# A change to a kernel

A Trainium2 kernel in Tile. Each change is traced through the code before it is run; then its result is given, and at the end why.

## The inputs

From the reference program:

~~~python
D_MODEL = 1024
BATCH = 1
SEQ = 256
DEPTH = 2
N_A = (DEPTH + 1) // 2
N_B = DEPTH // 2
HEAD_DIM = 64
A_GROUPS = 3
A_HEADS_PER_GROUP = 5
A_HEADS = A_GROUPS * A_HEADS_PER_GROUP
A_WIDTH = A_HEADS * HEAD_DIM
DILATED_PATTERNS = ((128, 1), (512, 4), (2048, 16))
QUERY_BLOCK = 128
ROT_DIM = HEAD_DIM // 4
ROPE_THETA = 500000.0
NEG_INF = -1e30
CHUNK = 128
GMLP_HALF = 2 * D_MODEL
GMLP_GROUPS = 8
N_EXPERT_GROUPS = 4
EXPERTS_PER_GROUP = 4
N_EXPERTS = N_EXPERT_GROUPS * EXPERTS_PER_GROUP
TOP_K_INNER = 2
D_EXPERT = 256
EPS = 1e-6
kernel_name = "hybrid_dilated_attn_gmlp_hmoe_encoder"
_drawn_inputs = setup_inputs
def setup_inputs(seed: int = 0) -> dict:
    key = jax.random.key(seed)
    ks = jax.random.split(key, 24)
    f32 = jnp.float32
    def nrm(k, shape, fan_in, s=1.0):
        return jax.random.normal(k, shape, f32) * (s * fan_in ** -0.5)
    def gain(k, shape):
        return 1.0 + 0.02 * jax.random.normal(k, shape, f32)
    D = D_MODEL
    return {
        "x": jax.random.normal(ks[0], (BATCH, SEQ, D), f32),
        "c": jax.random.normal(ks[1], (BATCH, D), f32),
        "norm_mix": gain(ks[2], (DEPTH, D)),
        "norm_ffn": gain(ks[3], (DEPTH, D)),
        "w_ada": nrm(ks[4], (DEPTH, D, 6 * D), D, 0.5),
        "b_ada": 0.01 * jax.random.normal(ks[5], (DEPTH, 6 * D), f32),
        "a_w_qkv": nrm(ks[6], (N_A, D, 3 * A_WIDTH), D),
        "a_w_o": nrm(ks[7], (N_A, A_WIDTH, D), A_WIDTH),
        "b_w_in": nrm(ks[8], (N_B, D, 2 * GMLP_HALF), D),
        "b_v_gain": gain(ks[9], (N_B, GMLP_HALF)),
        "b_w_s": nrm(ks[10], (N_B, GMLP_GROUPS, CHUNK, CHUNK), CHUNK),
        "b_b_s": 1.0 + 0.01 * jax.random.normal(ks[11], (N_B, GMLP_GROUPS, CHUNK), f32),
        "b_w_o": nrm(ks[12], (N_B, GMLP_HALF, D), GMLP_HALF),
        "r_w_group": nrm(ks[13], (DEPTH, D, N_EXPERT_GROUPS), D),
        "r_b_group": 0.01 * jax.random.normal(ks[14], (DEPTH, N_EXPERT_GROUPS), f32),
        "r_w_expert": nrm(ks[15], (DEPTH, N_EXPERT_GROUPS, D, EXPERTS_PER_GROUP), D),
        "r_b_expert": 0.01 * jax.random.normal(ks[16], (DEPTH, N_EXPERT_GROUPS, EXPERTS_PER_GROUP), f32),
        "e_w_gate": nrm(ks[17], (DEPTH, N_EXPERTS, D, D_EXPERT), D),
        "e_w_up": nrm(ks[18], (DEPTH, N_EXPERTS, D, D_EXPERT), D),
        "e_w_down": nrm(ks[19], (DEPTH, N_EXPERTS, D_EXPERT, D), D_EXPERT),
        "final_norm": gain(ks[20], (D,)),
    }
def setup_inputs(seed=0):
    import zlib
    import numpy as np
    out = dict(_drawn_inputs(seed))
    spreads = {}
    factors = {'norm_mix': 4.728,
     'norm_ffn': 3.771,
     'b_ada': 2.864,
     'b_v_gain': 8.0,
     'b_b_s': 8.0,
     'r_b_group': 5.013,
     'r_b_expert': 8.0,
     'final_norm': 2.951}
    for name, (base, spread) in spreads.items():
        noise = np.random.default_rng([zlib.crc32(name.encode()), seed]).standard_normal(out[name].shape)
        drawn = base * np.exp(spread * noise) if base else spread * noise
        out[name] = __import__('jax').numpy.asarray(drawn.astype(out[name].dtype))
    for name, factor in factors.items():
        out[name] = (out[name] * factor).astype(out[name].dtype)
    return out
~~~

## The kernel

This version passes the check below. Parts that the changes do not touch are left out, as marked.

~~~python
from contextlib import ExitStack
import concourse.bass as bass
import concourse.tile as tile
from concourse import mybir
from concourse._compat import with_exitstack
F32 = mybir.dt.float32
F32R = mybir.dt.float32r
BF16 = mybir.dt.bfloat16
I32 = mybir.dt.int32
U32 = mybir.dt.uint32
AF = mybir.ActivationFunctionType
OP = mybir.AluOpType
AX = mybir.AxisListType
PSUM = bass.MemoryType.PSUM
P = 128
D = 1024
T = 256
DC = D // P
NB = T // P
NH = 15
HD = 64
NE = 16
CAP = 64
NEG = -1e30
EPS = 1e-6
POS = (0, 2, 1)
W8, W4, K1 = 16, 8, 10
C_ID, C_TRI, C_IOTA, C_I4, C_COS, C_SIN, C_FOLD, C_N = 0, 128, 256, 320, 324, 340, 356, 388
K_B, K_NORM, K_VG, K_N = 0, 96, 128, 144
@with_exitstack
def encoder(ctx: ExitStack, tc: tile.TileContext, a: dict, out: bass.AP, dbg=None):
    nc = tc.nc
    ctx.enter_context(tc.manual_schedule())
    const = ctx.enter_context(tc.tile_pool(name="const", bufs=1))
    w8 = ctx.enter_context(tc.tile_pool(name="w8", bufs=W8))
    w4 = ctx.enter_context(tc.tile_pool(name="w4", bufs=W4))
    k1 = ctx.enter_context(tc.tile_pool(name="k1", bufs=K1))
    sm = ctx.enter_context(tc.tile_pool(name="sm", bufs=3))
    ps = ctx.enter_context(tc.tile_pool(name="ps", bufs=1, space=PSUM))
    def big(name, shape=(P, 2048), dt=F32):
        return w8.tile(list(shape), dt, name=name, tag="w8")
    def mid(name, shape=(P, D), dt=F32):
        return w4.tile(list(shape), dt, name=name, tag="w4")
    def small(name, shape=(P, T), dt=F32):
        return k1.tile(list(shape), dt, name=name, tag="k1")
    def warm(n):
        p = bank("warm")
        for _ in range(n):
            mm(p, zeros[:, 0:P], zeros, start=True, stop=True)
    def load(name, src, shape=(P, 2048)):
        t = big(name, shape)
        nc.sync.dma_start(t, src)
        return t
    def bank(name, shape=(P, 512)):
        return ps.tile(list(shape), F32, name=name, tag="b", bufs=4)
    def bank2(name, shape=(P, 1024)):
        return ps.tile(list(shape), F32, name=name, tag="s", bufs=2)
    mm = nc.tensor.matmul
    V, S, G = nc.vector, nc.scalar, nc.gpsimd
    def rows(src, n):
        return bass.AP(tensor=src.tensor, offset=src.offset, ap=[[0, P], [1, n]])
    X = [const.tile([P, D], F32, name=f"X{b}") for b in range(NB)]
    cact = const.tile([P, D], F32, name="cact")
    cst = const.tile([P, C_N], F32, name="cst")
# ... lines 65 to 68 left out
    cols = const.tile([P, K_N], F32, name="cols")
    nc.scalar.dma_start(cols, a["cols"])
    bp1 = const.tile([P, 96], F32, name="bp1")
    wr = const.tile([P, 2, DC, 32], F32, name="wr")
    rb = const.tile([P, 40], F32, name="rb")
    ident = cst[:, C_ID:C_ID + P]
    iota = cst[:, C_IOTA:C_IOTA + CAP]
    iota4 = cst[:, C_I4:C_I4 + 4]
    junk = const.tile([P, D], BF16, name="junk")
    nhalf = const.tile([P, 1], F32, name="nhalf")
    G.memset(nhalf, -0.5)
    tri = const.tile([P, P], BF16, name="tri")
    G.tensor_copy(tri, cst[:, C_TRI:C_TRI + P])
    ones = const.tile([P, P], BF16, name="ones")
    G.memset(ones, 1.0)
    zeros = const.tile([P, 512], BF16, name="zeros")
    G.memset(zeros, 0.0)
    LG = const.tile([P, NB, 8], F32, name="LG")
    G.memset(LG, NEG)
    LS = const.tile([P, NB, 8], F32, name="LS")
    G.memset(LS, NEG)
    modc = [const.tile([P, 48], F32, name=f"modc{l}") for l in range(2)]
    GS = {}
    ada_next = [0]
    gt = {}
    def ada_cols(l, i):
        if i < 8:
            return (i, 8 + i)
        if i < 12:
            return (16 + 2 * (i - 8), 17 + 2 * (i - 8))
        if i < 20:
            return (24 + i - 12, 32 + i - 12)
        return (40 + 2 * (i - 20), 41 + 2 * (i - 20))
    def gains(l, f, j0, j1):
        if (l, f) not in GS:
            GS[l, f] = (const.tile([P, DC], F32, name=f"G{l}{f}"), const.tile([P, DC], F32, name=f"B{l}{f}"))
        g, b = GS[l, f]
        sh, sc = (24, 32) if f else (0, 8)
        kb = K_B + 48 * l
        kn = K_NORM + 16 * l + 8 * f
        for j in [slice(j0, j1)]:
            o = lambda base: slice(base + j0, base + j1)
            V.tensor_tensor(g[:, j], modc[l][:, o(sc)], bp1[:, o(48 * l + sc)], op=OP.add)
            V.tensor_tensor(g[:, j], g[:, j], cols[:, o(kn)], op=OP.mult)
            V.tensor_tensor(b[:, j], modc[l][:, o(sh)], cols[:, o(kb + sh)], op=OP.add)
    def row_gate(l, f):
        c0 = 40 if f else 16
        col = sm.tile([P, DC], F32, name="gcol")
        V.tensor_tensor(col, modc[l][:, c0:c0 + 8], cols[:, K_B + 48 * l + c0:K_B + 48 * l + c0 + 8], op=OP.add)
        g = const.tile([P, D], F32, name=f"gt{l}{f}", tag="gt", bufs=2)
        for h in range(2):
            p = bank("pgt", (P, 4, P))
            for j in range(4):
                nc.tensor.transpose(p[:, j, :], col[:, 4 * h + j:4 * h + j + 1].to_broadcast([P, P]), ident)
            S.activation(g[:, h * 512:(h + 1) * 512], p.rearrange("p a b -> p (a b)"), AF.Copy)
        gt[l, f] = g
    def ada(n):
        for _ in range(n):
            if ada_next[0] >= 48:
                return
            l, i = divmod(ada_next[0], 24)
            ada_next[0] += 1
            ada_tile(l, i, load("wada", a["w_ada"][l, i]))
            if i == 7 and l > 0:
                gains(l, 0, 0, 8)
            elif i == 19:
                gains(l, 1, 0, 8)
    def ada_tile(l, i, w):
        for h, c in enumerate(ada_cols(l, i)):
            V.scalar_tensor_tensor(junk, w[:, h * D:(h + 1) * D], 1.0, cact, op0=OP.mult, op1=OP.mult,
                                   accum_out=modc[l][:, c:c + 1])
    def rstd_of(src, b):
        ss = sm.tile([P, 2], F32, name="ss")
        S.activation(junk, src, AF.Square, scale=1.0 / 32.0, accum_out=ss[:, 0:1])
        V.tensor_scalar_add(ss[:, 1:2], ss[:, 0:1], EPS)
        r = sm.tile([P, 1], F32, name="rstd")
        G.tensor_tensor(r, ss[:, 1:2], nhalf, op=OP.pow)
        return r
    def transpose_rows(xn, b, evac):
        for h in range(2):
            p = bank("ptr", (P, 4, P))
            for j in range(4):
                nc.tensor.transpose(p[:, j, :], xn[:, (4 * h + j) * P:(4 * h + j + 1) * P], ident)
            evac(b, h, p)
    def split(w, n, eng, m=P):
        hi, lo = mid("whi", dt=F32R), mid("wlo", dt=F32R)
        S.activation(hi[:m, :n], w, AF.Copy)
        eng.tensor_tensor(lo[:m, :n], w, hi[:m, :n].bitcast(F32), op=OP.subtract)
        return hi, lo
    def residual(y, g, b):
        t = mid("rt")
        for n in range(2):
            sl = slice(n * 512, (n + 1) * 512)
            V.tensor_tensor(t[:, sl], y[:, sl], g[:, sl], op=OP.mult)
            (V if n else G).tensor_tensor(X[b][:, sl], X[b][:, sl], t[:, sl], op=OP.add)
    RT = {}
    def router_prep(l):
        g, bb = GS[l, 1]
        wg = const.tile([P, DC, 32], F32, name="wg", tag="wg", bufs=1)
        V.tensor_tensor(wg, wr[:, l], g[:, :, None].to_broadcast([P, DC, 32]), op=OP.mult)
        p = bank("plb", (P, 20))
        for k in range(DC):
            mm(p, bb[:, k:k + 1].to_broadcast([P, P]), wr[:, l, k, 0:20], start=(k == 0), stop=(k == 7))
        lb = sm.tile([P, 20], F32, name="lb", bufs=1)
        V.tensor_tensor(lb, p, rb[:, 20 * l:20 * l + 20], op=OP.add)
        RT[l] = (wg, lb)
    def three(x, w):
        return ((x[0], w[0]), (x[0], w[1]), (x[1], w[0]))
    def attention():
# ... lines 178 to 183 left out
        def evac(b, h, p):
            o = xnT[:, 4 * h:4 * h + 4, b * P:(b + 1) * P]
            if h:
                V.tensor_copy(o, p)
            else:
                S.activation(o, p, AF.Copy)
# ... lines 190 to 195 left out
        def acc(b, n):
            return pq[b, n][:, :480] if n < 2 else pk[b][:, (n - 2) * 512:(n - 2) * 512 + 480]
        def project(o, j, w):
            for b in range(NB):
                for i, (x_, w_) in enumerate(three(hx, w)):
                    for n in range(2):
                        mm(o(b, n), x_[:, j, b * P:(b + 1) * P], w_[:, n * 480:(n + 1) * 480],
                           start=(j == 0 and i == 0), stop=(j == 7 and i == 2))
# ... lines 204 to 219 left out
        QK = [big("QK", (P, 30, HD)) for b in range(NB)]
# ... lines 221 to 229 left out
        VV = big("VV", (P, NB, 960))
        QT = [big("QT", (P, 8, T)) for _ in range(2)]
        def rope(b):
            r1, r2 = QK[b][:, :, 0:8], QK[b][:, :, 8:16]
            cos = cst[:, None, C_COS + 8 * b:C_COS + 8 * b + 8].to_broadcast([P, 30, 8])
            sin = cst[:, None, C_SIN + 8 * b:C_SIN + 8 * b + 8].to_broadcast([P, 30, 8])
            t = mid("rope", (P, 4, 30, 8))
            V.tensor_tensor(t[:, 0], r1, cos, op=OP.mult)
            V.tensor_tensor(t[:, 1], r2, sin, op=OP.mult)
            V.tensor_tensor(t[:, 2], r2, cos, op=OP.mult)
            V.tensor_tensor(t[:, 3], r1, sin, op=OP.mult)
            V.tensor_tensor(r1, t[:, 0], t[:, 1], op=OP.subtract)
            V.tensor_tensor(r2, t[:, 2], t[:, 3], op=OP.add)
        def turn_qk(b, u):
            p = bank2("pT", (P, 8, P))
            for c in range(8):
                w = P if c < 7 else HD
                src = QK[b].rearrange("p h d -> p (h d)")[:, u * 960 + c * P:u * 960 + c * P + w]
                nc.tensor.transpose(p[:w, c, :], src, ident)
            sl = slice(b * P, (b + 1) * P)
            S.activation(QT[u][:, 0:7, sl], p[:, 0:7, :], AF.Copy)
            V.tensor_copy(QT[u][:HD, 7, sl], p[:HD, 7, :])
# ... lines 252 to 275 left out
        def score(s):
            h, qb = divmod(s, 2)
            p = bank2("pS")
            for g in range(3):
                i = 3 * h + g
                r = slice((i % 2) * HD, (i % 2) * HD + HD)
                mm(p[:, POS[g] * T:(POS[g] + 1) * T], QT[0][r, i // 2, qb * P:(qb + 1) * P], QT[1][r, i // 2, :],
                   start=True, stop=True)
            return p
        def soften(s, p):
            e = mid("prob", (P, 768))
            mn = sm.tile([P, 1], F32, name="mn")
            V.tensor_tensor_reduce(e, p[:, :768], mask[:, s % 2, :], -0.125, -NEG, OP.add, OP.min, mn)
            tot[s] = sm.tile([P, 1], F32, name="tot")
            S.activation(e, e, AF.Exp, bias=mn, scale=-1.0, accum_out=tot[s])
            prob[s] = e
        def normalise(s):
            ri = sm.tile([P, 1], F32, name="ri")
            V.reciprocal(ri, tot.pop(s))
            V.tensor_scalar_mul(prob[s], prob[s], ri)
        def turn(s):
            h, qb = divmod(s, 2)
            if qb == 0:
                PT[h] = big("PT", (P, 6, T))
            e = prob.pop(s)
            for u in range(2):
                p = bank("pP", (P, 3, P))
                for c in range(3):
                    k = (3 * u + c) * P
                    nc.tensor.transpose(p[:, c, :], e[:, k:k + P], ident)
                S.activation(PT[h][:, 3 * u:3 * u + 3, qb * P:(qb + 1) * P], p, AF.Copy)
# ... lines 307 to 321 left out
        def load_wo(i):
            if i < 3:
                wo[i] = load("wo", a["w_o"][2 * i * P:(2 * i + 2) * P, :].rearrange("(k p) d -> p k d", p=P), (P, 2, D))
            else:
                wo[i] = big("wo", (P, 2, D))
                nc.sync.dma_start(wo[i][:, 0, :], a["w_o"][6 * P:7 * P, :])
                nc.sync.dma_start(wo[i][:HD, 1, :], a["w_o"][7 * P:7 * P + HD, :])
        def split_wo(c):
            m = P if c < 7 else HD
            return split(wo[c // 2][:m, c % 2, :], D, G, m)
# ... lines 332 to 362 left out
        for b in range(NB):
            for c in (6, 7):
                proj_out(y, b, ox, ws[c], c, P if c < 7 else HD, False, c == 7)
            residual(y[b], gt[0, 0], b)
    def proj_out(y, b, x, w, c, m, first, last):
        for i, (x_, w_) in enumerate(three(x, w)):
            for n in range(2):
                mm(y[b][:, n * 512:(n + 1) * 512], x_[:m, c, b * P:(b + 1) * P], w_[:m, n * 512:(n + 1) * 512],
                   start=(first and i == 0), stop=(last and i == 2))
    def gating():
        g, bb = GS[1, 0]
        hx = (big("hhi", (P, DC, T), F32R), big("hlo", (P, DC, T), F32R))
        rs = [rstd_of(X[b], b) for b in range(NB)]
        xn = [mid("xn") for b in range(NB)]
        for b in range(NB):
            V.tensor_scalar_mul(xn[b], X[b], rs[b])
        def evac(b, h, p):
            t = mid("hk", (P, 4, P))
            for j in range(4):
                k = 4 * h + j
                if j % 2:
                    S.activation(t[:, j, :], p[:, j, :], AF.Identity, bias=bb[:, k:k + 1], scale=g[:, k:k + 1])
                else:
                    V.tensor_scalar(t[:, j, :], p[:, j, :], g[:, k:k + 1], bb[:, k:k + 1],
                                    op0=OP.mult, op1=OP.add)
            o = hx[0][:, 4 * h:4 * h + 4, b * P:(b + 1) * P]
            S.activation(o, t, AF.Copy)
            V.tensor_tensor(hx[1][:, 4 * h:4 * h + 4, b * P:(b + 1) * P], t, o.bitcast(F32), op=OP.subtract)
        for b in range(NB):
            transpose_rows(xn[b], b, evac)
        win, ws = {}, {}
        def fetch(i):
            if i < 32:
                t = i // 2
                if i % 2 == 0:
                    win[t] = load("win", a["w_in"][t])
                ws[i] = split(win[t][:, (i % 2) * D:(i % 2 + 1) * D], D, G)
                if i % 2:
                    del win[t]
        wo, wos = {}, {}
        def fetch_o(c):
            if c < 16:
                if c % 2 == 0:
                    wo[c // 2] = load("bwo", a["b_wo"][c // 2], (P, 2, D))
                wos[c] = split(wo[c // 2][:, c % 2, :], D, G)
        vv = [big("vv") for b in range(NB)]
        st = [sm.tile([P, 4, 6], F32, name="bst") for b in range(NB)]
        fetch(0)
        fetch(1)
        for n in range(4):
            pv = [bank("pvv") for b in range(NB)]
            for q in range(4):
                i = 4 * n + q
                fetch(i + 2)
                w = ws.pop(i)
                for b in range(NB):
                    for k in range(2):
                        kc = 2 * q + k
                        for u, (x_, w_) in enumerate(three(hx, w)):
                            mm(pv[b], x_[:, kc, b * P:(b + 1) * P], w_[:, k * 512:(k + 1) * 512],
                               start=(kc == 0 and u == 0), stop=(kc == 7 and u == 2))
            for b in range(NB):
                S.activation(vv[b][:, n * 512:(n + 1) * 512], pv[b], AF.Gelu)
                V.bn_stats(st[b][:, n, :], vv[b][:, n * 512:(n + 1) * 512])
            ada(2)
        for b in range(NB):
            mv = sm.tile([P, 2], F32, name="bmv")
            V.bn_aggr(mv, st[b].rearrange("p a b -> p (a b)"))
            r = sm.tile([P, 2], F32, name="lrs")
            V.tensor_scalar_add(r[:, 0:1], mv[:, 1:2], EPS)
            G.tensor_tensor(r[:, 1:2], r[:, 0:1], nhalf, op=OP.pow)
            V.tensor_scalar(vv[b], vv[b], mv[:, 0:1], r[:, 1:2], op0=OP.subtract, op1=OP.mult)
        wb = big("wb", (P, 2, 8, P))
        wsb, bsb = wb[:, 0], wb[:, 1]
        nc.sync.dma_start(wsb, a["w_s"])
        nc.sync.dma_start(bsb, rows(a["b_s"], D))
        gx = ([big("ghi", (P, 8, T), F32R) for _ in range(2)], [big("glo", (P, 8, T), F32R) for _ in range(2)])
        uT = {}
        def gate_chunk(c):
            p = bank("pvs", (P, T))
            for b in range(NB):
                mm(p[:, b * P:(b + 1) * P], vv[b][:, c * P:(c + 1) * P], wsb[:, c // 2, :], start=True, stop=True)
            t = small("gch", (P, NB, P))
            V.scalar_tensor_tensor(t, p.rearrange("p (b q) -> p b q", b=NB), cols[:, K_VG + c:K_VG + c + 1],
                                   bsb[:, c // 2:c // 2 + 1, :].to_broadcast([P, NB, P]), op0=OP.mult, op1=OP.add)
            tf = t.rearrange("p b q -> p (b q)")
            V.tensor_tensor(tf, tf, uT[c // 4][:, c % 4, :], op=OP.mult)
            hi = gx[0][c // 8][:, c % 8, :]
            S.activation(hi, tf, AF.Copy)
            V.tensor_tensor(gx[1][c // 8][:, c % 8, :], tf, hi.bitcast(F32), op=OP.subtract)
        for n in range(4):
            pu = [bank("pu", (P, 2, T)) for _ in range(2)]
            for q in range(4):
                i = 16 + 4 * n + q
# ... lines 457 to 460 left out
                for k in range(2):
                    kc = 2 * q + k
                    for f in range(4):
                        for u, (x_, w_) in enumerate(three(hx, w)):
                            mm(pu[f // 2][:, f % 2, :], w_[:, k * 512 + f * P:k * 512 + (f + 1) * P], x_[:, kc, :],
                               start=(kc == 0 and u == 0 and f % 2 == 0), stop=(kc == 7 and u == 2),
                               skip_group_check=True)
                if n > 0:
                    gate_chunk(4 * (n - 1) + q)
            uT[n] = mid("uT", (P, 4, T))
            for u in range(2):
                S.activation(uT[n][:, 2 * u:2 * u + 2, :], pu[u], AF.Gelu)
            ada(1)
        y = [bank2("y") for b in range(NB)]
        for c in range(16):
# ... lines 476 to 478 left out
            if 2 <= c < 5:
                gate_chunk(11 + c)
            xg = (gx[0][c // 8], gx[1][c // 8])
            for b in range(NB):
                if c < 14:
# ... lines 484 to 494 left out
    def experts(l):
        g, bb = GS[l, 1]
# ... lines 497 to 518 left out
        L = sm.tile([P, NB, 16], F32, name="L", bufs=1)
        for b in range(NB):
            mm(pt[:, b, :], lt[:, b * P:(b + 1) * P], cst[:, C_FOLD:C_FOLD + 32], start=True, stop=True)
        for b in range(NB):
            V.scalar_tensor_tensor(LG[:, b, 0:4], pt[:, b, 0:4], rs[b], lb[:, 0:4], op0=OP.mult, op1=OP.add)
        for b in range(NB):
            V.scalar_tensor_tensor(L[:, b, :], pt[:, b, 4:20], rs[b], lb[:, 4:20], op0=OP.mult, op1=OP.add)
        xnf = big("xnf", (P, NB, D))
        xhi = big("xhi", (P, NB, D), F32R)
        xlo = big("xlo", (P, NB, D), F32R)
        for b in range(NB):
            S.activation(xnf[:, b, :], X[b], AF.Copy, scale=rs[b])
            S.activation(xhi[:, b, :], X[b], AF.Copy, scale=rs[b])
            G.tensor_tensor(xlo[:, b, :], xnf[:, b, :], xhi[:, b, :].bitcast(F32), op=OP.subtract)
        m8 = sm.tile([P, 2, NB, 8], F32, name="m8", bufs=1)
        i8 = sm.tile([P, 2, NB, 8], U32, name="i8", bufs=1)
        for b in range(NB):
            V.max(m8[:, 0, b, :], LG[:, b, :])
        for b in range(NB):
            V.max_index(i8[:, 0, b, :], m8[:, 0, b, :], LG[:, b, :])
        fi = sm.tile([P, 3, NB], F32, name="fi", bufs=1)
        V.tensor_copy(fi[:, 0, :], i8[:, 0, :, 0])
        ohg = sm.tile([P, NB, 4], F32, name="ohg", bufs=1)
        i4 = iota4[:, None, :].to_broadcast([P, NB, 4])
        V.tensor_tensor(ohg, i4, fi[:, 0, :, None].to_broadcast([P, NB, 4]), op=OP.is_equal)
        tmp = sm.tile([P, NB, 4, 4], F32, name="tmp", bufs=1)
        for b in range(NB):
            V.tensor_tensor(tmp[:, b], L[:, b, :].rearrange("p (g e) -> p e g", e=4),
                            ohg[:, b, None, :].to_broadcast([P, 4, 4]), op=OP.mult)
        V.tensor_reduce(LS[:, :, 0:4], tmp, axis=AX.X, op=OP.add)
        for b in range(NB):
            V.max(m8[:, 1, b, :], LS[:, b, :])
        for b in range(NB):
            V.max_index(i8[:, 1, b, :], m8[:, 1, b, :], LS[:, b, :])
        V.tensor_copy(fi[:, 1:3, :], i8[:, 1, :, 0:2].rearrange("p b k -> p k b"))
        oh = sm.tile([P, 2, NB, 4], F32, name="oh", bufs=1)
        for k in range(2):
            V.tensor_tensor(oh[:, k], i4, fi[:, 1 + k, :, None].to_broadcast([P, NB, 4]), op=OP.is_equal)
        ain = sm.tile([P, NB, 4], F32, name="ain", bufs=1)
        V.tensor_tensor(ain, oh[:, 0], oh[:, 1], op=OP.add)
        a16 = sm.tile([P, NB, 4, 4], BF16, name="a16", bufs=1)
        for b in range(NB):
            V.tensor_tensor(a16[:, b], ohg[:, b, :, None].to_broadcast([P, 4, 4]),
                            ain[:, b, None, :].to_broadcast([P, 4, 4]), op=OP.mult)
        af = a16.rearrange("p b g e -> p b (g e)")
        pr = bank("pr", (P, NB, NE))
        mm(pr[:, 0, :], tri, af[:, 0, :], start=True, stop=True)
        mm(pr[:, 1, :], ones, af[:, 0, :], start=True, stop=False)
        mm(pr[:, 1, :], tri, af[:, 1, :], start=False, stop=True)
        rk = sm.tile([P, NB, NE], F32, name="rk", bufs=1)
        V.tensor_tensor(rk, pr, af, op=OP.mult)
        sel = big("sel", (P, NB, NE, CAP), F32R)
        for h in range(2):
            for b in range(NB):
                es = slice(8 * h, 8 * h + 8)
                V.tensor_tensor(sel[:, b, es, :], iota[:, None, :].to_broadcast([P, 8, CAP]),
                                rk[:, b, es, None].to_broadcast([P, 8, CAP]), op=OP.is_equal)
        z = sm.tile([P, NB, 5], F32, name="z", bufs=1)
        V.tensor_tensor(z[:, :, 0:4], LG[:, :, 0:4], m8[:, 0, :, 0:1].to_broadcast([P, NB, 4]), op=OP.subtract)
        V.tensor_tensor(z[:, :, 4:5], m8[:, 1, :, 1:2], m8[:, 1, :, 0:1], op=OP.subtract)
        S.activation(z, z, AF.Exp)
        dn = sm.tile([P, 2, NB], F32, name="dn", bufs=1)
        V.tensor_reduce(dn[:, 0, :], z[:, :, 0:4], axis=AX.X, op=OP.add)
        V.tensor_scalar_add(dn[:, 1, :], z[:, :, 4], 1.0)
        V.reciprocal(dn, dn)
        V.tensor_tensor(dn[:, 0, :], dn[:, 0, :], dn[:, 1, :], op=OP.mult)
        V.tensor_tensor(dn[:, 1, :], dn[:, 0, :], z[:, :, 4], op=OP.mult)
        for k in range(2):
            V.tensor_tensor(oh[:, k], oh[:, k], dn[:, k, :, None].to_broadcast([P, NB, 4]), op=OP.mult)
        V.tensor_tensor(oh[:, 0], oh[:, 0], oh[:, 1], op=OP.add)
        gate = sm.tile([P, NB, 4, 4], F32, name="gate", bufs=1)
        for b in range(NB):
            V.tensor_tensor(gate[:, b], ohg[:, b, :, None].to_broadcast([P, 4, 4]),
                            oh[:, 0, b, None, :].to_broadcast([P, 4, 4]), op=OP.mult)
        gf = gate.rearrange("p b g e -> p b (g e)")
        sg = big("sg", (P, NB, NE, CAP))
        for h in range(4):
            for b in range(NB):
                es = slice(4 * h, 4 * h + 4)
                G.tensor_tensor(sg[:, b, es, :], sel[:, b, es, :].bitcast(F32),
                                gf[:, b, es, None].to_broadcast([P, 4, CAP]), op=OP.mult)
        pc = bank("pc", (P, NE))
        for b in range(NB):
            mm(pc, ones, af[:, b, :], start=(b == 0), stop=(b == 1))
        mc = sm.tile([P, 2, 8], F32, name="mc", bufs=1)
        V.tensor_reduce(mc[:, 0, :], pc.rearrange("p (q e) -> p q e", e=2), axis=AX.X, op=OP.max)
        nx = sm.tile([P, 8], I32, name="nx", bufs=1)
        V.tensor_scalar(mc[:, 1, :], mc[:, 0, :], CAP + 0.5, None, op0=OP.is_gt)
        V.scalar_tensor_tensor(mc[:, 1, :], mc[:, 0, :], 2 * CAP + 0.5, mc[:, 1, :], op0=OP.is_gt, op1=OP.add)
        V.scalar_tensor_tensor(nx, mc[:, 0, :], 3 * CAP + 0.5, mc[:, 1, :], op0=OP.is_gt, op1=OP.add)
        self_ = sel.rearrange("p b e c -> p b (e c)")
        sgf = sg.rearrange("p b e c -> p b (e c)")
        xeT, wts, pgu = {}, {}, {}
        def gather(q, part=None):
            if not part:
                xeT[q] = big("xeT", (P, DC, T))
            for h in range(4) if part is None else (2 * part, 2 * part + 1):
                p = bank("pg", (P, 2, T))
                for u in range(2):
                    d = 2 * h + u
                    for b in range(NB):
                        for xi, x_ in enumerate((xhi, xlo)):
                            mm(p[:, u, :], x_[:, b, d * P:(d + 1) * P], self_[:, b, q * T:(q + 1) * T],
                               start=(b == 0 and xi == 0), stop=(b == 1 and xi == 1), skip_group_check=True)
                for u in range(2):
                    d = 2 * h + u
                    if u:
                        S.activation(xeT[q][:, d, :], p[:, u, :], AF.Identity, bias=bb[:, d:d + 1],
                                     scale=g[:, d:d + 1])
                    else:
                        V.tensor_scalar(xeT[q][:, d, :], p[:, u, :], g[:, d:d + 1], bb[:, d:d + 1],
                                        op0=OP.mult, op1=OP.add)
        def weights(p, part):
            if part == 0:
                wts[p] = {}
                for k2 in range(2):
                    for e in range(2):
                        wts[p][e, k2] = load("wgu", a["e_gu"][l, 2 * p + e, k2])
            else:
                for e in range(2):
                    wts[p][e] = load("wdn", a["e_dn"][l, 2 * p + e], (P, 2, D))
        def gate_up(p, o, x, c0, k0, k1):
            for k in range(k0, k1):
                for e in range(2):
                    mm(o[e * CAP:(e + 1) * CAP, :], x[:, k, c0 + e * CAP:c0 + (e + 1) * CAP],
                       wts[p][e, k // 4][:, (k % 4) * 512:(k % 4 + 1) * 512], start=(k == 0), stop=(k == 7),
                       skip_group_check=True)
        def slots(src):
            t = bank("pst", (P, T))
            for b in range(NB):
                nc.tensor.transpose(t[:, b * P:(b + 1) * P], src(b), ident)
            gs_ = sm.tile([P, 1], F32, name="gs", bufs=4)
            S.activation(junk[:, :T], t, AF.Copy, accum_out=gs_)
            st = small("ST", dt=F32R)
            V.tensor_scalar(st, t, 0.0, None, op0=OP.is_gt)
            return gs_, st
        def activate(o, gs_):
            s = small("silu")
            S.activation(s, o[:, 0:T], AF.Silu)
            V.scalar_tensor_tensor(s, o[:, T:2 * T], gs_, s, op0=OP.mult, op1=OP.mult)
            return s
        def turn(s):
            t = bank("pat", (P, 2, P))
            for f in range(2):
                nc.tensor.transpose(t[:, f, :], s[:, f * P:(f + 1) * P], ident)
            o = small("atT", (P, 2, P))
            V.tensor_copy(o, t)
            return o
        def down(p, at):
            hi, lo = mid("yhi", dt=F32R), mid("ylo", dt=F32R)
            for n in range(2):
                t = bank("pd")
                for f in range(2):
                    for e in range(2):
                        mm(t[e * CAP:(e + 1) * CAP, :], at[:, f, e * CAP:(e + 1) * CAP],
                           wts[p][e][:, f, n * 512:(n + 1) * 512], start=(f == 0), stop=(f == 1),
                           skip_group_check=True)
                sl = slice(n * 512, (n + 1) * 512)
                S.activation(hi[:, sl], t, AF.Copy)
                V.tensor_tensor(lo[:, sl], t, hi[:, sl].bitcast(F32), op=OP.subtract)
            return hi, lo
        y = [bank2("y") for b in range(NB)]
        def scatter(st, Y, first, last):
            for b in range(NB):
                for xi in range(2):
                    for n in range(2):
                        mm(y[b][:, n * 512:(n + 1) * 512], st[:, b * P:(b + 1) * P],
                           Y[xi][:, n * 512:(n + 1) * 512], start=(first and xi == 0),
                           stop=(last and xi == 1), skip_group_check=True)
        def extra(p):
            v = nc.values_load(nx[0:1, p:p + 1], min_val=0, max_val=3)
            with tc.If(v > 0):
                rx = sm.tile([P, NB, 2], F32, name="rx", bufs=1)
                V.tensor_copy(rx, rk[:, :, 2 * p:2 * p + 2])
                with tc.For_i(0, v, 1):
                    V.tensor_scalar_add(rx, rx, -float(CAP))
                    sx = small("sx", (P, NB, 2, CAP), F32R)
                    gx = small("gx", (P, NB, 2, CAP))
                    for b in range(NB):
                        V.tensor_tensor(sx[:, b], iota[:, None, :].to_broadcast([P, 2, CAP]),
                                        rx[:, b, :, None].to_broadcast([P, 2, CAP]), op=OP.is_equal)
                        V.tensor_tensor(gx[:, b], sx[:, b].bitcast(F32),
                                        gf[:, b, 2 * p:2 * p + 2, None].to_broadcast([P, 2, CAP]), op=OP.mult)
                    sxf = sx.rearrange("p b e c -> p b (e c)")
                    gxf = gx.rearrange("p b e c -> p b (e c)")
                    xe = mid("xe", (P, DC, P))
                    for d in range(DC):
                        t = bank("pgx", (P, P))
                        for b in range(NB):
                            for xi, x_ in enumerate((xhi, xlo)):
                                mm(t, x_[:, b, d * P:(d + 1) * P], sxf[:, b, :], start=(b == 0 and xi == 0),
                                   stop=(b == 1 and xi == 1))
                        V.tensor_scalar(xe[:, d, :], t, g[:, d:d + 1], bb[:, d:d + 1], op0=OP.mult, op1=OP.add)
                    gs_, st = slots(lambda b: gxf[:, b, :])
                    o = bank("pgux")
                    gate_up(p, o, xe, 0, 0, 8)
                    scatter(st, down(p, turn(activate(o, gs_))), False, False)
        gather(0)
        nxt = slots(lambda b: sgf[:, b, 0:P])
        for b in range(NB):
            for n in range(2):
                mm(y[b][:, n * 512:(n + 1) * 512], zeros[:, 0:P], zeros, start=True, stop=False,
                   skip_group_check=True)
        prev = None
        weights(0, 0)
        for p in range(8):
            gs_, st = nxt
            weights(p, 1)
            pgu[p] = bank("pgu")
            gate_up(p, pgu[p], xeT[p // 2], (p % 2) * P, 0, 8)
            act = activate(pgu[p], gs_)
            if p + 1 < 8:
                nxt = slots(lambda b: sgf[:, b, (p + 1) * P:(p + 2) * P])
            if p < 6:
                gather(p // 2 + 1, p % 2)
            at = turn(act)
            if prev:
                scatter(*prev, False, False)
            prev = (st, down(p, at))
            if p < 7:
                weights(p + 1, 0)
            extra(p)
            if p == 5:
                row_gate(l, 1)
        scatter(*prev, False, True)
        for b in range(NB):
            residual(y[b], gt[l, 1], b)
    attention()
    if dbg: dbg("X_attn", X)
    experts(0)
# ... lines 749 to 753 left out
    fn = const.tile([P, D], F32, name="fn", tag="gt", bufs=2)
    nc.scalar.dma_start(fn, rows(a["final_norm"], D))
    for b in range(NB):
        r = rstd_of(X[b], b)
        o = big("o", (P, D))
        V.scalar_tensor_tensor(o, X[b], r, fn, op0=OP.mult, op1=OP.mult)
        nc.sync.dma_start(out[b * P:(b + 1) * P, :], o)
def _layout(np, i):
    f = lambda n: np.asarray(i[n])
    ada = f("w_ada").transpose(0, 2, 1).reshape(2, 6, DC, P, D)
    tiles = []
    for s in (0, 3):
        tiles.append(np.stack([ada[:, s], ada[:, s + 1]], axis=3))
        tiles.append(ada[:, s + 2].reshape(2, 4, 2, P, D).transpose(0, 1, 3, 2, 4))
    w_ada = np.concatenate(tiles, axis=1).reshape(2, 24, P, 2 * D)
    perm = [g * 5 + h for h in range(5) for g in range(3)]
    qkv = f("a_w_qkv")[0].reshape(D, 3, NH, HD)[:, :, perm, :].reshape(DC, P, 3, NH * HD)
    w_qk = qkv[:, :, 0:2].reshape(DC, P, 2 * NH * HD)
    w_v = qkv[:, :, 2].reshape(4, 2, P, NH * HD).transpose(0, 2, 1, 3)
    w_o = f("a_w_o")[0].reshape(NH, HD, D)[perm].reshape(NH * HD, D)
# ... lines 774 to 776 left out
    b_wo = f("b_w_o")[0].reshape(8, 2, P, D).transpose(0, 2, 1, 3)
    gu = np.stack([f("e_w_gate"), f("e_w_up")], axis=3).reshape(2, NE, 2, 4, P, 512)
    e_gu = gu.transpose(0, 1, 2, 4, 3, 5).reshape(2, NE, 2, P, 2048)
    e_dn = f("e_w_down").reshape(2, NE, 2, P, D).transpose(0, 1, 3, 2, 4).reshape(2, NE, P, 2048)
    w_r = np.zeros((P, 2, DC, 32), np.float32)
    w_r[..., 0:4] = f("r_w_group").reshape(2, DC, P, 4).transpose(2, 0, 1, 3)
    w_r[..., 4:20] = f("r_w_expert").transpose(0, 2, 1, 3).reshape(2, DC, P, 16).transpose(2, 0, 1, 3)
    rb = np.concatenate([f("r_b_group"), f("r_b_expert").reshape(2, 16)], axis=1).reshape(1, 40)
    col = lambda v, n: v.reshape(n, P).T
    cols = np.concatenate([col(f("b_ada").reshape(-1), 96)]
                          + [col(f(n)[l], DC) for l in range(2) for n in ("norm_mix", "norm_ffn")]
# ... lines 788 to 807 left out
def kernel(**inputs):
    import numpy as np
    import concourse.bacc as bacc
    from concourse.bass_utils import run_bass_kernel_spmd
    arrays = _layout(np, inputs)
    nc = bacc.Bacc("TRN2", target_bir_lowering=False, num_devices=1)
    a = {n: nc.dram_tensor(n, v.shape, F32, kind="ExternalInput").ap() for n, v in arrays.items()}
    out = nc.dram_tensor("out", (T, D), F32, kind="ExternalOutput").ap()
    with tile.TileContext(nc) as tc:
        encoder(tc, a, out)
    r = run_bass_kernel_spmd(nc, [arrays], core_ids=[0])
    return r.results[0]["out"].reshape(1, T, D)
~~~

## The check

Each version is built for the chip and then run in the instruction-level simulator with its race detector on. The run must end, and the outputs must be finite and agree with the reference within bounds. A version can fail by a data race, a semaphore race, a deadlock, NaN or inf, wrong values, a read of memory that it has not written, or a refusal by the build. The simulator fills memory that was never written with NaN and refuses most reads of bytes that still belong to an earlier tile. Tile gives a tile its slot at its first write; tiles of one tag take their slots in the order in which the code first writes them, while other ready work may be reordered; a deadlock over slots is found when the kernel is built. The race detector takes semaphore waits and drains, with what follows from them, as order. Queue order serves between TensorE's matmuls and transposes, except in the row-tile case below; on another engine it does not order a compute instruction's write after an earlier compute instruction's read, whatever the distance. It also counts as data races, when nothing orders them, two engines on one PSUM bank and 32-partition quadrant, reads included; two matmuls from different row tiles of one tiling mode into one bank and quadrant; and two Pool instructions in which different Q7 cores both read or both write the same 16 partitions, the cores being counted from each operand's start partition. A wait on an engine's compute instruction covers its earlier compute instructions. Most reads of SBUF or PSUM bytes last written under another tensor's name are refused, padding included.

## Change 1, to the kernel above

~~~diff
--- before.py
+++ after.py
@@ -20,11 +20,12 @@
 NH = 15
 HD = 64
 NE = 16
-CAP = 64
+CAP = 32
+SL = 2 * CAP
 NEG = -1e30
 EPS = 1e-6
 POS = (0, 2, 1)
-W8, W4, K1 = 16, 8, 10
+W8, W4, K1 = 16, 8, 9
 C_ID, C_TRI, C_IOTA, C_I4, C_COS, C_SIN, C_FOLD, C_N = 0, 128, 256, 320, 324, 340, 356, 388
 K_B, K_NORM, K_VG, K_N = 0, 96, 128, 144
 @with_exitstack
@@ -83,6 +84,11 @@
     G.memset(ones, 1.0)
     zeros = const.tile([P, 512], BF16, name="zeros")
     G.memset(zeros, 0.0)
+    sg = [const.tile([P, NB, 2, SL], F32, name=f"sg{i}") for i in range(3)]
+    for t in sg:
+        G.memset(t, 0.0)
+    sx = const.tile([P, NB, 2, SL], F32R, name="sx")
+    G.memset(sx.bitcast(F32), 0.0)
     LG = const.tile([P, NB, 8], F32, name="LG")
     G.memset(LG, NEG)
     LS = const.tile([P, NB, 8], F32, name="LS")
@@ -406,6 +412,7 @@
                     wo[c // 2] = load("bwo", a["b_wo"][c // 2], (P, 2, D))
                 wos[c] = split(wo[c // 2][:, c % 2, :], D, G)
         vv = [big("vv") for b in range(NB)]
+        gx = ([big("ghi", (P, 8, T), F32R) for _ in range(2)], [big("glo", (P, 8, T), F32R) for _ in range(2)])
         st = [sm.tile([P, 4, 6], F32, name="bst") for b in range(NB)]
         fetch(0)
         fetch(1)
@@ -436,7 +443,6 @@
         wsb, bsb = wb[:, 0], wb[:, 1]
         nc.sync.dma_start(wsb, a["w_s"])
         nc.sync.dma_start(bsb, rows(a["b_s"], D))
-        gx = ([big("ghi", (P, 8, T), F32R) for _ in range(2)], [big("glo", (P, 8, T), F32R) for _ in range(2)])
         uT = {}
         def gate_chunk(c):
             p = bank("pvs", (P, T))
@@ -562,12 +568,11 @@
                             ain[:, b, None, :].to_broadcast([P, 4, 4]), op=OP.mult)
         af = a16.rearrange("p b g e -> p b (g e)")
         pr = bank("pr", (P, NB, NE))
-        mm(pr[:, 0, :], tri, af[:, 0, :], start=True, stop=True)
-        mm(pr[:, 1, :], ones, af[:, 0, :], start=True, stop=False)
-        mm(pr[:, 1, :], tri, af[:, 1, :], start=False, stop=True)
+        for b in range(NB):
+            mm(pr[:, b, :], tri, af[:, b, :], start=True, stop=True)
         rk = sm.tile([P, NB, NE], F32, name="rk", bufs=1)
         V.tensor_tensor(rk, pr, af, op=OP.mult)
-        sel = big("sel", (P, NB, NE, CAP), F32R)
+        sel = mid("sel", (P, NB, NE, CAP), F32R)
         for h in range(2):
             for b in range(NB):
                 es = slice(8 * h, 8 * h + 8)
@@ -591,43 +596,39 @@
             V.tensor_tensor(gate[:, b], ohg[:, b, :, None].to_broadcast([P, 4, 4]),
                             oh[:, 0, b, None, :].to_broadcast([P, 4, 4]), op=OP.mult)
         gf = gate.rearrange("p b g e -> p b (g e)")
-        sg = big("sg", (P, NB, NE, CAP))
-        for h in range(4):
+        def weigh(p):
+            t = sg[p % 3]
+            es = slice(2 * p, 2 * p + 2)
             for b in range(NB):
-                es = slice(4 * h, 4 * h + 4)
-                G.tensor_tensor(sg[:, b, es, :], sel[:, b, es, :].bitcast(F32),
-                                gf[:, b, es, None].to_broadcast([P, 4, CAP]), op=OP.mult)
-        pc = bank("pc", (P, NE))
-        for b in range(NB):
-            mm(pc, ones, af[:, b, :], start=(b == 0), stop=(b == 1))
+                G.tensor_tensor(t[:, b, :, b * CAP:(b + 1) * CAP], sel[:, b, es, :].bitcast(F32),
+                                gf[:, b, es, None].to_broadcast([P, 2, CAP]), op=OP.mult)
+            return t
+        pc = bank("pc", (P, NB, NE))
+        mm(pc, ones, af, start=True, stop=True)
+        mb = sm.tile([P, NB, 8], F32, name="mb", bufs=1)
+        V.tensor_reduce(mb, pc.rearrange("p b (q e) -> p b q e", e=2), axis=AX.X, op=OP.max)
         mc = sm.tile([P, 2, 8], F32, name="mc", bufs=1)
-        V.tensor_reduce(mc[:, 0, :], pc.rearrange("p (q e) -> p q e", e=2), axis=AX.X, op=OP.max)
+        V.tensor_tensor(mc[:, 0, :], mb[:, 0, :], mb[:, 1, :], op=OP.max)
         nx = sm.tile([P, 8], I32, name="nx", bufs=1)
         V.tensor_scalar(mc[:, 1, :], mc[:, 0, :], CAP + 0.5, None, op0=OP.is_gt)
         V.scalar_tensor_tensor(mc[:, 1, :], mc[:, 0, :], 2 * CAP + 0.5, mc[:, 1, :], op0=OP.is_gt, op1=OP.add)
         V.scalar_tensor_tensor(nx, mc[:, 0, :], 3 * CAP + 0.5, mc[:, 1, :], op0=OP.is_gt, op1=OP.add)
-        self_ = sel.rearrange("p b e c -> p b (e c)")
-        sgf = sg.rearrange("p b e c -> p b (e c)")
         xeT, wts, pgu = {}, {}, {}
-        def gather(q, part=None):
-            if not part:
-                xeT[q] = big("xeT", (P, DC, T))
-            for h in range(4) if part is None else (2 * part, 2 * part + 1):
-                p = bank("pg", (P, 2, T))
-                for u in range(2):
-                    d = 2 * h + u
-                    for b in range(NB):
-                        for xi, x_ in enumerate((xhi, xlo)):
-                            mm(p[:, u, :], x_[:, b, d * P:(d + 1) * P], self_[:, b, q * T:(q + 1) * T],
-                               start=(b == 0 and xi == 0), stop=(b == 1 and xi == 1), skip_group_check=True)
-                for u in range(2):
-                    d = 2 * h + u
-                    if u:
-                        S.activation(xeT[q][:, d, :], p[:, u, :], AF.Identity, bias=bb[:, d:d + 1],
-                                     scale=g[:, d:d + 1])
-                    else:
-                        V.tensor_scalar(xeT[q][:, d, :], p[:, u, :], g[:, d:d + 1], bb[:, d:d + 1],
-                                        op0=OP.mult, op1=OP.add)
+        def gather(o, d0, d1):
+            for d in range(d0, d1):
+                if d % 4 == 0:
+                    xeT[o, d // 4] = big("xeT", (P, 4, 8, SL))
+                p = bank("pg", (P, 8, SL))
+                for b in range(NB):
+                    for xi, x_ in enumerate((xhi, xlo)):
+                        mm(p[:, :, b * CAP:(b + 1) * CAP], x_[:, b, d * P:(d + 1) * P],
+                           sel[:, b, 8 * o:8 * o + 8, :], start=(b == 0 and xi == 0), stop=(xi == 1),
+                           skip_group_check=True)
+                t = xeT[o, d // 4][:, d % 4]
+                if d % 2:
+                    S.activation(t, p, AF.Identity, bias=bb[:, d:d + 1], scale=g[:, d:d + 1])
+                else:
+                    V.tensor_scalar(t, p, g[:, d:d + 1], bb[:, d:d + 1], op0=OP.mult, op1=OP.add)
         def weights(p, part):
             if part == 0:
                 wts[p] = {}
@@ -637,16 +638,15 @@
             else:
                 for e in range(2):
                     wts[p][e] = load("wdn", a["e_dn"][l, 2 * p + e], (P, 2, D))
-        def gate_up(p, o, x, c0, k0, k1):
-            for k in range(k0, k1):
+        def gate_up(p, o, x):
+            for k in range(DC):
                 for e in range(2):
-                    mm(o[e * CAP:(e + 1) * CAP, :], x[:, k, c0 + e * CAP:c0 + (e + 1) * CAP],
-                       wts[p][e, k // 4][:, (k % 4) * 512:(k % 4 + 1) * 512], start=(k == 0), stop=(k == 7),
-                       skip_group_check=True)
+                    mm(o[e * SL:(e + 1) * SL, :], x(k, e), wts[p][e, k // 4][:, (k % 4) * 512:(k % 4 + 1) * 512],
+                       start=(k == 0), stop=(k == 7), skip_group_check=True)
         def slots(src):
             t = bank("pst", (P, T))
             for b in range(NB):
-                nc.tensor.transpose(t[:, b * P:(b + 1) * P], src(b), ident)
+                nc.tensor.transpose(t[:, b * P:(b + 1) * P], src[:, b].rearrange("p e c -> p (e c)"), ident)
             gs_ = sm.tile([P, 1], F32, name="gs", bufs=4)
             S.activation(junk[:, :T], t, AF.Copy, accum_out=gs_)
             st = small("ST", dt=F32R)
@@ -670,7 +670,7 @@
                 t = bank("pd")
                 for f in range(2):
                     for e in range(2):
-                        mm(t[e * CAP:(e + 1) * CAP, :], at[:, f, e * CAP:(e + 1) * CAP],
+                        mm(t[e * SL:(e + 1) * SL, :], at[:, f, e * SL:(e + 1) * SL],
                            wts[p][e][:, f, n * 512:(n + 1) * 512], start=(f == 0), stop=(f == 1),
                            skip_group_check=True)
                 sl = slice(n * 512, (n + 1) * 512)
@@ -692,54 +692,72 @@
                 V.tensor_copy(rx, rk[:, :, 2 * p:2 * p + 2])
                 with tc.For_i(0, v, 1):
                     V.tensor_scalar_add(rx, rx, -float(CAP))
-                    sx = small("sx", (P, NB, 2, CAP), F32R)
-                    gx = small("gx", (P, NB, 2, CAP))
+                    gx = small("gx", (P, NB, 2, SL))
                     for b in range(NB):
-                        V.tensor_tensor(sx[:, b], iota[:, None, :].to_broadcast([P, 2, CAP]),
+                        V.tensor_tensor(sx[:, b, :, b * CAP:(b + 1) * CAP], iota[:, None, :].to_broadcast([P, 2, CAP]),
                                         rx[:, b, :, None].to_broadcast([P, 2, CAP]), op=OP.is_equal)
+                    for b in range(NB):
                         V.tensor_tensor(gx[:, b], sx[:, b].bitcast(F32),
-                                        gf[:, b, 2 * p:2 * p + 2, None].to_broadcast([P, 2, CAP]), op=OP.mult)
+                                        gf[:, b, 2 * p:2 * p + 2, None].to_broadcast([P, 2, SL]), op=OP.mult)
                     sxf = sx.rearrange("p b e c -> p b (e c)")
-                    gxf = gx.rearrange("p b e c -> p b (e c)")
-                    xe = mid("xe", (P, DC, P))
-                    for d in range(DC):
-                        t = bank("pgx", (P, P))
+                    xr = mid("xr")
+                    for n in range(2):
+                        t = bank("pgx")
                         for b in range(NB):
                             for xi, x_ in enumerate((xhi, xlo)):
-                                mm(t, x_[:, b, d * P:(d + 1) * P], sxf[:, b, :], start=(b == 0 and xi == 0),
+                                mm(t, sxf[:, b, :], x_[:, b, n * 512:(n + 1) * 512], start=(b == 0 and xi == 0),
                                    stop=(b == 1 and xi == 1))
-                        V.tensor_scalar(xe[:, d, :], t, g[:, d:d + 1], bb[:, d:d + 1], op0=OP.mult, op1=OP.add)
-                    gs_, st = slots(lambda b: gxf[:, b, :])
+                        if n:
+                            V.tensor_copy(xr[:, n * 512:(n + 1) * 512], t)
+                        else:
+                            S.activation(xr[:, n * 512:(n + 1) * 512], t, AF.Copy)
+                    xe = mid("xe", (P, DC, P))
+                    for h in range(2):
+                        t = bank("pxe", (P, 4, P))
+                        for j in range(4):
+                            nc.tensor.transpose(t[:, j, :], xr[:, (4 * h + j) * P:(4 * h + j + 1) * P], ident)
+                        for j in range(4):
+                            d = 4 * h + j
+                            if j % 2:
+                                S.activation(xe[:, d, :], t[:, j, :], AF.Identity, bias=bb[:, d:d + 1],
+                                             scale=g[:, d:d + 1])
+                            else:
+                                V.tensor_scalar(xe[:, d, :], t[:, j, :], g[:, d:d + 1], bb[:, d:d + 1],
+                                                op0=OP.mult, op1=OP.add)
+                    gs_, st = slots(gx)
                     o = bank("pgux")
-                    gate_up(p, o, xe, 0, 0, 8)
+                    gate_up(p, o, lambda k, e: xe[:, k, e * SL:(e + 1) * SL])
                     scatter(st, down(p, turn(activate(o, gs_))), False, False)
-        gather(0)
-        nxt = slots(lambda b: sgf[:, b, 0:P])
+        weights(0, 0)
+        gather(0, 0, 8)
+        nxt = slots(weigh(0))
+        sgn = weigh(1)
         for b in range(NB):
             for n in range(2):
                 mm(y[b][:, n * 512:(n + 1) * 512], zeros[:, 0:P], zeros, start=True, stop=False,
                    skip_group_check=True)
         prev = None
-        weights(0, 0)
         for p in range(8):
             gs_, st = nxt
+            pgu[p] = bank("pgu")
+            gate_up(p, pgu[p], lambda k, e: xeT[p // 4, k // 4][:, k % 4, 2 * (p % 4) + e, :])
             weights(p, 1)
-            pgu[p] = bank("pgu")
-            gate_up(p, pgu[p], xeT[p // 2], (p % 2) * P, 0, 8)
+            if p < 7:
+                weights(p + 1, 0)
+            extra(p)
             act = activate(pgu[p], gs_)
             if p + 1 < 8:
-                nxt = slots(lambda b: sgf[:, b, (p + 1) * P:(p + 2) * P])
-            if p < 6:
-                gather(p // 2 + 1, p % 2)
+                nxt = slots(sgn)
+                if p + 2 < 8:
+                    sgn = weigh(p + 2)
+            if p < 4:
+                gather(1, 2 * p, 2 * p + 2)
+            if p == 5:
+                row_gate(l, 1)
             at = turn(act)
             if prev:
                 scatter(*prev, False, False)
             prev = (st, down(p, at))
-            if p < 7:
-                weights(p + 1, 0)
-            extra(p)
-            if p == 5:
-                row_gate(l, 1)
         scatter(*prev, False, True)
         for b in range(NB):
             residual(y[b], gt[l, 1], b)
~~~

### Trace

1. Hunks in order.
 - Constants: `CAP` 64→32, `SL`=64, `K1` 10→9.
 - Const pool: three `sg` tiles and one `sx`, zeroed on Pool.
 - `gating`: the `gx` tile() calls move earlier (tag w8).
 - Router: `pr` gives per-block ranks; `sel` goes from w8 to w4.
 - `weigh` replaces the bulk `sg`; `pc` counts per block; `mb` is new.
 - `gather(o, d0, d1)` fills `xeT[o, d // 4]` from a strided bank.
 - `gate_up`, `slots`, `down`: signatures and `SL` slices.
 - `extra`: shared `sx`, row-form gather into `xr`, then transposes.
 - Main loop: `weights` and `extra` move before `activate`, and `row_gate` moves up.

2. Space. Pools in bytes per partition: w8 16×8192 = 131072, w4 8×4096 = 32768, k1 9×1024 = 9216, together 173056. Const: X 8192, cact 4096, cst 1568, cols 576, bp1 384, wr 2048, rb 160, junk 2048, nhalf 32, tri and ones 512, zeros 1024, `sg` 3072, `sx` 1024, LG and LS 128, modc 384, GS 256, gt 8192, wg 1024; sum 34720. The sm pool, padded to 32 bytes, is about 2560 with `mb` at 64. Total is 210336 against about 212,800, so about 2.4 KiB is left. Net growth is 4096 − 1024 + 64 = 3136. Lines 65-68, 178-183 and 497-518 are left out and might hold more const or sm tiles; the printed ones fit.

3. `gx` moved in `gating`. Does it take slots early? A slot is taken at first write, and the first writes remain in `gate_chunk`. No effect.

4. Ranks. `mm(pr[:, b, :], tri, af[:, b, :], start=True, stop=True)` runs twice in one bank. The second start clears bits, not data, and nothing accumulates afterwards, so `pr[:, 0]` survives. `rk` is now an inclusive rank within the block, 0 where unselected. `iota` is cut to its first 32 entries, and the same comparison as before picks ranks in the first 32, given that the table starts at 1 (its values are left out).

5. Counts. `mm(pc, ones, af, ...)` has 2×16 = 32 columns on both sides. The reduce goes [P,2,8,2]→[P,2,8], then the maximum over blocks is taken. A block holds 128 tokens; thresholds 32.5, 64.5 and 96.5 give 0..3 extra rounds, which covers 32×4 = 128. `max_val=3` holds.

6. `gather`, d=0, o=0. `p` is (P,8,64), exactly one bank. Block 0 writes columns 64j..64j+31, block 1 columns 64j+32..64j+63, each 8×32 = 256 columns, matching `sel[:, b, 8 * o:8 * o + 8, :]`. Could block 1, which has no start, add to stale data? Start at (b=0, xi=0) clears the whole bank's bits, as the Trainium skill says under PSUM, and block 0 sets only the columns that its strided output addresses. Block 1's first matmul therefore overwrites and its second adds. All 512 columns are written before the evacuation. The stop after block 0 has no hardware effect, and `skip_group_check=True` covers the group check.

7. `xeT[o, d // 4]` is 4×8×64 floats = 8192 bytes, one w8 slot, created at d=0 and d=4. For p=0, `x(k, e)` reads expert index e; for p=3, 6+e of o=0; for p=4, index e of o=1. `gather(1, 2 * p, 2 * p + 2)` for p=0..3 fills d=0..7, with the tiles created at p=0 and p=2, all before `gate_up(4)`. Covered.

8. w8 occupancy. `xnf` is dead after the `xlo` subtraction. At p=3 after both `weights` calls: `xhi`, `xlo` (2), `xeT` (4), wgu(3) (4, still needed by `extra(3)`), wdn(3) (2), wgu(4) (4), which is 16 of 16. Does any load wait for something behind it? `xeT[0, *]` was last read by `gate_up(3)`, which is already issued, and wdn(2) was last read by `down(2)` in the earlier trip. At p=0: 2+2+4+2+4 = 14, and `xeT[1,0]` follows `extra(0)`. At p=7 no wgu is loaded. No cycle.

9. w4 occupancy. `sel` takes 2×16×32×4 = 4096 bytes and lives through the gathers and `weigh(7)`. The worst point is inside `extra(p)`: `sel`, the previous `yhi` and `ylo` (their scatter now comes after `extra`), `xr`, `xe`, and a new `yhi` and `ylo`, hence 7 of 8. This fits. For k1: previous ST, current ST, then `gx`, ST, silu and atT in the loop, 6 of 9. `gs` uses at most two or three of four.

10. PSUM tag b. `pgu[p]` now stays live through `extra(p)`. Inside, `pgx`, `pxe` and `pst` are each drained in turn; `pgux` lives until its `activate`, then come `pat` and `pd`. The peak is about 3 of 4. `y` holds both "s" slots and was started by the zero matmuls before the loop, so `scatter(..., False, False)` in `extra(0)` adds to written data.

11. `weigh`. Block b writes `t[:, b, :, b * CAP:(b + 1) * CAP]`; the other half of each row keeps the startup zeros. The writes for p, p+3 and p+6 hit the same halves, so no stale half appears. `sg[(p+2)%3]` was last read by the transposes for p−1, an ordinary write after read on a tile that Tile tracks. Both inputs and the output of the Pool multiply start at partition 0, in SBUF, so each Q7 core keeps to its own 16 partitions.

12. `slots(sg tile)`: `src[:, b]` is [P,2,64], flattened to 128 columns e·64+s. After the transposes, partition e·64+s has its tokens in 256 columns. This matches `o[e * SL:(e + 1) * SL, :]` in `gate_up` and the same slices in `down`. Output starts of 0 and 64 are legal column tiles in separate quadrants, so their starts do not clear each other. `gs_` sums one gate or zero; an empty slot gives zero.

13. `extra`. Round 1 subtracts 32, so rank 33 matches the first iota entry and unselected tokens go to −32. `sx[:, b, :, b * CAP:(b + 1) * CAP]` is rewritten each round and the other half stays zero. `gx` reads all of `sx[:, b]`: is every byte written? `G.memset(sx.bitcast(F32), 0.0)` covers the other half under the same tile name. The back edge is a full barrier, so the rewrite follows the matmuls of the previous trip.

14. `mm(t, sxf[:, b, :], x_[...])`: K = 128 tokens, 128 slots out, 512 columns, one bank, both operands F32R. Four matmuls accumulate with one start. `xr` [slot, D] is copied out in halves and transposed in 128-column pieces, and `g`, `bb` apply per d afterwards, the same mathematics as before. One question is whether the builder objects to F32R matmul bytes first written by an F32 memset. Later F32R writes cover only half. Zero is exact in either format; the Trainium skill does not say that such a producer is refused.

15. Names. `sg` and `sx` are no longer assigned inside `experts` or `extra`, so the outer tiles are seen. `sgn` is set before the loop and renewed for p+2<8; at p=6 `slots(sgn)` uses weigh(7). `row_gate(l, 1)` at p=5 still precedes `residual`. `self_`, `sgf` and `gxf` have no remaining printed use.

16. Weighing. No certain fault was found. The riskiest new access is the strided two-block accumulation in `gather`, closed by `start=(b == 0 and xi == 0)` with disjoint columns. Next come the F32 memset under the F32R `sx` and the 2.4 KiB of room, both touching what is not printed. The forecast is a pass, with a build refusal as the main remaining risk.

Verdict before the run: it passes the check (chance of passing: 84 in 100).

### Result

The version deadlocked.

~~~text
DeadlockException: Deadlock detected!
Tile pgx_1571 (needed by I-1549, BassTileConditionalBlock from kernel.py::690) is waiting for a slot of tag 'b' of pool 'ps' (bufs=4); only 1 of that tag's slots is held (by pgu_1506), but this control-flow block can't start until as many are free as its body uses.
If the tiles on a line above must be live at the same time, raise bufs= for their tag or give some of them another tag.
  line 834, in kernel: with tile.TileContext(nc) as tc:
~~~

## Trying a fix

The message says that the conditional block in `extra` cannot start while `pgu` holds one of the four tag-`b` slots, because it needs as many free as its body uses. The body writes nine such tiles: two `pgx`, two `pxe`, `pst`, `pgux`, `pat`, two `pd`. So it needs all four slots free; three are. `pgu[p]` is last read by `activate(pgu[p], gs_)`, and the change put `extra(p)` in front of that line. The block waits for `pgu`, and the reader that would free it comes after the block. Step 10 counted live banks, not the block's reservation. One repair is to empty `pgu` before the block. `bufs=5` cannot serve: four plus two times two banks are already all eight. Swapping the two calls keeps the early weight loads and the early `extra`.

~~~diff
--- before.py
+++ after.py
@@ -745,6 +745,6 @@
             if p < 7:
                 weights(p + 1, 0)
+            act = activate(pgu[p], gs_)
             extra(p)
-            act = activate(pgu[p], gs_)
             if p + 1 < 8:
                 nxt = slots(sgn)
~~~

After `activate`, no printed tag-`b` tile is held at the block, so all four slots can be free. The silu tile now lives across it: k1 holds two `ST` and one silu, plus `gx`, `ST`, silu and `atT` inside, 7 of 9. Tag w4 holds three, plus four inside, 7 of 8; w8 still peaks at 16 of 16. The main risk is what the deadlock hid: the F32 memset under F32R `sx`, or left-out allocations. Chance of passing: 82 in 100.

The patched version passed the check.

The run confirms that emptying `pgu[p]` before the block ends the slot deadlock, and that the F32 memset under F32R `sx` is accepted; it was not run on a chip. The patch cures the fault for the check. It gives up one part of the change, `extra(p)` ahead of `activate`; the early weight loads stay. Using fewer banks inside the body is another place to mend.

## Why change 1 failed

The deciding rule comes from the message: a conditional block cannot start until as many slots of a tag are free as its body uses. Under `tc.manual_schedule()`, a tile written before the block whose reader comes after it keeps its slot while the block waits. Where such slots, of tiles that the body does not use, and the body's need together exceed `bufs`, the wait can never end. Before the change `extra(p)` followed `activate`, `turn` and `down`, so `pgu[p]` was already consumed and all four slots could be free.

On a chip. The build stops while the instructions are being ordered, so no program exists and nothing reaches a chip.

The trace in hindsight. Step 10 went wrong: "Inside, `pgx`, `pxe` and `pst` are each drained in turn ... The peak is about 3 of 4." It assumed that tiles inside `with tc.If(v > 0)` take and return slots one by one while outer tiles stay live. Setting the body's nine `bank(...)` uses beside the moved line `act = activate(pgu[p], gs_)` would have shown a need of four with one slot held.

Step 9 also counted live tiles rather than the block's need, but its sums survive for the version it traced: w4 needs `xr`, `xe`, `yhi`, `ylo` beside three held, 7 of 8; k1 needs four beside two held, 6 of 9. In the patched version the silu tile is held too, so k1 reaches 7 of 9.

Step 16 ranked the strided gather and the F32 memset as the risks. The patched version keeps both and passed, so neither is a fault for this check. The trace named no second fault.

To carry over. When, under `tc.manual_schedule()`, a change leaves a conditional block between the first write of a tile and its last reader, or gives the body of such a block more tiles, add, per tag, the slots held across the block by tiles that its body does not use to the slots the whole body uses (the number of its tiles of the tag, taken as no more than `bufs`, since the earlier body wrote more than four `b` tiles and passed), and compare the sum with `bufs`. Do not count slots inside the block as freed one at a time.
